# A change to a kernel

A Trainium2 kernel in Tile. Each change is traced through the code before it is run; then its result is given, and at the end why.

## The inputs

From the reference program:

~~~python
D_MODEL = 1024
BATCH = 1
SEQ = 1024
DEPTH = 1
N_META = 16
GRID_W = 64
HEAD_DIM = 128
N_Q_HEADS = 8
N_KV_HEADS = 2
Q_GROUP = N_Q_HEADS // N_KV_HEADS
Q_WIDTH = N_Q_HEADS * HEAD_DIM
KV_WIDTH = N_KV_HEADS * HEAD_DIM
RNN_WIDTH = D_MODEL
RNN_BLOCKS = 8
RNN_BLOCK = RNN_WIDTH // RNN_BLOCKS
CONV_W = 4
CONV_PAD_L = CONV_W // 2
CONV_PAD_R = CONV_W - 1 - CONV_PAD_L
RG_C = 8.0
ROPE_THETA = 10000.0
ROPE_AXIS_DIM = HEAD_DIM // 2
ROPE_PAIRS = ROPE_AXIS_DIM // 2
Q_BLOCK = 128
D_FF = ((8 * D_MODEL + 3 * 256 - 1) // (3 * 256)) * 256
IN_WIDTH = Q_WIDTH + 2 * KV_WIDTH + 2 * RNN_WIDTH + 2 * D_MODEL
EPS = 1e-6
kernel_name = 'hybrid_rglru_axial_gqa_encoder_block'
_drawn_inputs = setup_inputs
def setup_inputs(seed: int = 0) -> dict:
    key = jax.random.key(seed)
    ks = jax.random.split(key, 20)
    f32 = jnp.float32
    def nrm(k, shape, fan_in):
        return jax.random.normal(k, shape, f32) * (fan_in ** -0.5)
    x = jax.random.normal(ks[0], (BATCH, SEQ, D_MODEL), f32)
    meta_tokens = jax.random.normal(ks[1], (N_META, D_MODEL), f32)
    norm1_g = 1.0 + 0.05 * jax.random.normal(ks[2], (DEPTH, D_MODEL), f32)
    w_in = nrm(ks[3], (DEPTH, D_MODEL, IN_WIDTH), D_MODEL)
    conv_w = nrm(ks[4], (DEPTH, CONV_W, RNN_WIDTH), CONV_W)
    conv_b = 0.02 * jax.random.normal(ks[5], (DEPTH, RNN_WIDTH), f32)
    rg_wa = nrm(ks[6], (DEPTH, 2, RNN_BLOCKS, RNN_BLOCK, RNN_BLOCK), RNN_BLOCK)
    rg_ba = 0.02 * jax.random.normal(ks[7], (DEPTH, 2, RNN_WIDTH), f32)
    rg_wx = nrm(ks[8], (DEPTH, 2, RNN_BLOCKS, RNN_BLOCK, RNN_BLOCK), RNN_BLOCK)
    rg_bx = 0.02 * jax.random.normal(ks[9], (DEPTH, 2, RNN_WIDTH), f32)
    a_c = jax.random.uniform(ks[10], (DEPTH, 2, RNN_WIDTH), f32, 0.9, 0.999)
    s = a_c ** (1.0 / RG_C)
    rg_lambda = jnp.log(s) - jnp.log1p(-s)
    q_norm_g = 1.0 + 0.05 * jax.random.normal(ks[11], (DEPTH, HEAD_DIM), f32)
    k_norm_g = 1.0 + 0.05 * jax.random.normal(ks[12], (DEPTH, HEAD_DIM), f32)
    w_out = nrm(ks[13], (DEPTH, D_MODEL, D_MODEL), D_MODEL)
    norm2_g = 1.0 + 0.05 * jax.random.normal(ks[14], (DEPTH, D_MODEL), f32)
    w_ffn_in = nrm(ks[15], (DEPTH, D_MODEL, 2 * D_FF), D_MODEL)
    w_ffn_out = nrm(ks[16], (DEPTH, D_FF, D_MODEL), D_FF)
    return {'x': x, 'meta_tokens': meta_tokens, 'norm1_g': norm1_g, 'w_in': w_in,
            'conv_w': conv_w, 'conv_b': conv_b, 'rg_wa': rg_wa, 'rg_ba': rg_ba,
            'rg_wx': rg_wx, 'rg_bx': rg_bx, 'rg_lambda': rg_lambda,
            'q_norm_g': q_norm_g, 'k_norm_g': k_norm_g, 'w_out': w_out,
            'norm2_g': norm2_g, 'w_ffn_in': w_ffn_in, 'w_ffn_out': w_ffn_out}
def setup_inputs(seed=0):
    import zlib
    import numpy as np
    out = dict(_drawn_inputs(seed))
    spreads = {}
    factors = {'meta_tokens': 2.69, 'rg_ba': 41.979, 'rg_bx': 27.751, 'q_norm_g': 8.0, 'k_norm_g': 8.0}
    for name, (base, spread) in spreads.items():
        noise = np.random.default_rng([zlib.crc32(name.encode()), seed]).standard_normal(out[name].shape)
        drawn = base * np.exp(spread * noise) if base else spread * noise
        out[name] = __import__('jax').numpy.asarray(drawn.astype(out[name].dtype))
    for name, factor in factors.items():
        out[name] = (out[name] * factor).astype(out[name].dtype)
    return out
~~~

## The kernel

This version passes the check below. Parts that the changes do not touch are left out, as marked.

~~~python
import math
from contextlib import ExitStack
import concourse.bass as bass
import concourse.tile as tile
from concourse import mybir
from concourse._compat import with_exitstack
F32 = mybir.dt.float32
F32R = mybir.dt.float32r
F16 = mybir.dt.float16
BF16 = mybir.dt.bfloat16
AF = mybir.ActivationFunctionType
ALU = mybir.AluOpType
AX = mybir.AxisListType
ENG = mybir.EngineType
PSUM = bass.MemoryType.PSUM
D = 1024
T = 1024
NM = 16
NK = T + NM
HD = 128
NH = 8
NKV = 2
NB = 8
DFF = 2816
NF = DFF // 128
EPS = 1e-6
C0 = NM + 512
PG = 4 * C0
KC = 348
KLO = T + 128
KPAIR = KLO + T
COL_Q, COL_K, COL_XR, COL_GR, COL_GA, COL_GM = 0, 1024, 1536, 2560, 3584, 4608
N_PAGES = 15
N_T4 = 12
N_T2 = 10
N_EARLY = 3
@with_exitstack
def tile_hybrid_encoder_block(
    ctx: ExitStack,
    tc: tile.TileContext,
    x: bass.AP,
    meta_tokens: bass.AP,
    norm1_g: bass.AP,
    w_in: bass.AP,
    conv_w: bass.AP,
    conv_b: bass.AP,
    rg_wa: bass.AP,
    rg_ba: bass.AP,
    rg_wx: bass.AP,
    rg_bx: bass.AP,
    rg_lambda: bass.AP,
    q_norm_g: bass.AP,
    k_norm_g: bass.AP,
    w_out: bass.AP,
    norm2_g: bass.AP,
    w_ffn_in: bass.AP,
    w_ffn_out: bass.AP,
    ident_in: bass.AP,
    cos_in: bass.AP,
    sin_in: bass.AP,
    out: bass.AP,
):
    nc = tc.nc
    V, S, G, PE, SP = nc.vector, nc.scalar, nc.gpsimd, nc.tensor, nc.sync
    x = x[0]
    out = out[0]
    w_in = w_in[0]
    w_out = w_out[0]
    w_ffn_in = w_ffn_in[0]
    w_ffn_out = w_ffn_out[0]
    dram = ctx.enter_context(tc.tile_pool(name="dram", bufs=1, space=bass.MemoryType.DRAM))
    const = ctx.enter_context(tc.tile_pool(name="const", bufs=1))
    pages = ctx.enter_context(tc.tile_pool(name="pages", bufs=N_PAGES))
    small = ctx.enter_context(tc.tile_pool(name="small", bufs=4))
    rawp = ctx.enter_context(tc.tile_pool(name="rawp", bufs=3))
    small.tile([128, 24], F32, bufs=1, name="shift")
    def page(shape, dtype, name):
        return pages.tile(shape, dtype, tag="pg", name=name)
    def raw_tile(shape):
        return rawp.tile(shape, F32, tag="raw", name="raw")
    def f32(ap):
        return ap.bitcast(F32)
    def split(src, hi, lo, eng=None):
        S.activation(out=hi, in_=src, func=AF.Copy)
        (eng or V).tensor_tensor(out=lo, in0=src, in1=f32(hi), op=ALU.subtract)
    def mm3(ps, terms):
        n = len(terms)
        for k, (lh, ll, rh, rl) in enumerate(terms):
            PE.matmul(out=ps, lhsT=lh, rhs=rh, start=(k == 0), stop=False)
            PE.matmul(out=ps, lhsT=lh, rhs=rl, start=False, stop=False)
            PE.matmul(out=ps, lhsT=ll, rhs=rh, start=False, stop=(k == n - 1))
    ident = const.tile([128, 128], F32, name="ident")
    SP.dma_start(out=ident, in_=ident_in)
    ones = const.tile([1, 128], F32, name="ones")
    V.memset(ones, 1.0)
    mask = const.tile([1, 3 * KC - NK], F32, name="mask")
    V.memset(mask, -1e30)
    q_d = [dram.tile([HD, T], F32, name=f"q_d{h}") for h in range(NH)]
    rm_d = [dram.tile([128, T], F32, name=f"rm_d{b}") for b in range(NB)]
    mix_d = [dram.tile([4, 128, T], F32, name=f"mix_d{kh}") for kh in range(2)]
    def rstd(sq_sum, n, count, tag, scale=1.0):
        k = sq_sum.shape[1]
        v, sd, r, e = (small.tile([128, 4], F32, tag=tag + nm, name=tag + nm)[:n, :k] for nm in ("v", "s", "r", "e"))
        V.tensor_scalar(out=v, in0=sq_sum, scalar1=1.0 / count, scalar2=EPS, op0=ALU.mult, op1=ALU.add)
        S.activation(out=sd, in_=v, func=AF.Sqrt)
        V.reciprocal(out=r, in_=sd)
        V.tensor_tensor(out=e, in0=r, in1=r, op=ALU.mult)
        V.tensor_tensor(out=e, in0=e, in1=v, op=ALU.mult)
        V.tensor_scalar(out=e, in0=e, scalar1=-0.5 * scale, scalar2=1.5 * scale, op0=ALU.mult, op1=ALU.add)
        V.tensor_tensor(out=r, in0=r, in1=e, op=ALU.mult)
        return r
    def norm_rows(rows, n, gain, y):
        ss = small.tile([128, 1], F32, name="ss")
        S.activation(out=y, in_=rows, func=AF.Square, accum_out=ss[:n])
        r = rstd(ss[:n], n, D, "n")
        V.scalar_tensor_tensor(out=y, in0=rows, scalar=r, in1=gain[:n], op0=ALU.mult, op1=ALU.mult)
    def real(c):
        return NM if c == 0 else 0
    kv_pool = tc.tile_pool(name="kv", bufs=1)
    kvp = kv_pool.__enter__()
    kT = kvp.tile([128, 2, NKV, NK], F32R, name="kT")
    vt = kvp.tile([128, 9, 2, NKV * HD], F16, name="vt")
    undo = kvp.tile([128, 1], F32, name="undo")
    X = [[[None, None], [None, None]], [[None, None], [None, None]]]
# ... lines 125 to 128 left out
    def xs(hl, kk, c, a, b):
        return X[hl][kk // 4][c][:, kk % 4, a:b]
    psp = tc.tile_pool(name="ps0", bufs=1, space=PSUM)
    ps0 = psp.__enter__()
    def bank0(name):
        tag, bufs = ("bs", 4) if name in ("xT", "gate", "qTps") else ("bk", 4)
        return ps0.tile([128, 512], F32, tag=tag, bufs=bufs, name=name)
    def load_block(col, eng=None):
        raw = raw_tile([128, 8, 128])
        SP.dma_start(out=raw, in_=w_in[:, col:col + 128].rearrange("(k p) c -> p k c", p=128))
        w = page([128, 2, 8, 128], F32R, "wblk")
        split(raw, w[:, 0], w[:, 1], eng)
        return w
    def feat_project(ps, w, c, a, b):
        mm3(ps, [(w[:, 0, kk], w[:, 1, kk], xs(0, kk, c, a, b), xs(1, kk, c, a, b)) for kk in range(8)])
    REAL = [(0, NM, C0, 0), (1, 0, 512, 512)]
    ALL = [(0, 0, C0 // 2, 0), (0, C0 // 2, C0, C0 // 2), (1, 0, 512, C0)]
    def project(name, w, chunks):
        for c, a, e, o in chunks:
            ps = bank0(name)
            feat_project(ps[:, 0:e - a], w, c, a, e)
            yield ps[:, 0:e - a], o, e - a
    p1a_pool = tc.tile_pool(name="p1a", bufs=2)
    pa = p1a_pool.__enter__()
    g1b = pa.tile([128, D], F32, bufs=1, name="g1b")
    qgb = pa.tile([128, HD], F32, bufs=1, name="qgb")
    kgb = pa.tile([128, HD], F32, bufs=1, name="kgb")
    rope = page([128, 2, 8, HD], F32, "rope")
    cosT, sinT = rope[:, 0], rope[:, 1]
    vm = pa.tile([128, NKV * HD], F32, bufs=1, name="vm")
    xt = {}
    slots = []
    def load_x(t):
        if not slots:
            p = page([128, 2, D], F32, "xp")
            slots.extend([p[:, 0], p[:, 1]])
        d = slots.pop(0)
        if t == "m":
            xt[t] = d[:NM]
            SP.dma_start(out=xt[t], in_=meta_tokens)
        else:
            xt[t] = d
            SP.dma_start(out=d, in_=x[128 * t:128 * t + 128])
    def load_group(col, js=range(4), eng=None):
        gp = []
        for j in js:
            raw = raw_tile([128, 2, 512])
            SP.dma_start(out=raw, in_=w_in[256 * j:256 * j + 256, col:col + 512].rearrange("(k p) c -> p k c", p=128))
            w = page([128, 2, 2, 512], F32R, "wgrp")
            split(raw, w[:, :, 0], w[:, :, 1], eng)
            gp.append(w)
        return gp
    def norm1_rows(t):
        y = pa.tile([128, D], F32, name="y")
        n = NM if t == "m" else 128
        norm_rows(xt.pop(t), n, g1b, y[:n])
        return t, y
    def norm1_T(t, y):
        n, c, o = (NM, 0, 0) if t == "m" else (128, t // 4, real(t // 4) + 128 * (t % 4))
        for kh in range(2):
            ps = bank0("xT")
            for k in range(4):
                PE.transpose(out=ps[:, n * k:n * k + n], in_=y[:n, 512 * kh + 128 * k:512 * kh + 128 * k + 128], identity=ident[:n, :n])
            src = ps[:, 0:4 * n].rearrange("p (k t) -> p k t", k=4)
            split(src, X[0][kh][c][:, :, o:o + n], X[1][kh][c][:, :, o:o + n])
    def nat_project(ps, w, c, o):
        mm3(ps, [(xs(0, kk, c, o, o + 128), xs(1, kk, c, o, o + 128), w[kk // 2][:, kk % 2, 0], w[kk // 2][:, kk % 2, 1]) for kk in range(8)])
    def swap_terms(dst, src, sn, nh):
        s4 = src.rearrange("p h (a f i) -> p h a f i", a=2, f=2)
        d4 = dst.rearrange("p h (a f i) -> p h a f i", a=2, f=2)
        n4 = sn.rearrange("p (a f i) -> p a f i", a=2, f=2)
        for f in range(2):
            V.tensor_tensor(
                out=d4[:, :, :, f], in0=s4[:, :, :, 1 - f],
                in1=n4[:, :, f].unsqueeze(1).to_broadcast([128, nh, 2, 32]), op=ALU.mult,
            )
    def head_norm_rope(ps, n, nh, gain, t, scale):
        src = ps.rearrange("p (h d) -> p h d", h=nh)
        sq = pa.tile([128, HD], F32, name="sq")
        ss = small.tile([128, 4], F32, name="hs")
        for h in range(nh):
            S.activation(out=sq[:n], in_=src[:, h], func=AF.Square, accum_out=ss[:n, h:h + 1])
        r = rstd(ss[:n, :nh], n, HD, "h", scale)
        qn = pa.tile([128, 4, HD], F32, bufs=3, name="qn")
        for h in range(nh):
# ... lines 214 to 216 left out
        qs = pa.tile([128, 4, HD], F32, name="qs")
        swap_terms(qs[:, :nh], qn[:, :nh], sinT[:, t], nh)
        V.tensor_tensor(out=qn[:, :nh], in0=qn[:, :nh], in1=cosT[:, t].unsqueeze(1).to_broadcast([128, nh, HD]), op=ALU.mult)
        V.tensor_tensor(out=qn[:, :nh], in0=qn[:, :nh], in1=qs[:, :nh], op=ALU.add)
        return qn
    def emit_kv(t, w):
        c, o, n = (0, 0, NM) if t == "m" else (t // 4, real(t // 4) + 128 * (t % 4), 128)
        ps = bank0("kvps")
        nat_project(ps, w, c, o)
        if t == "m":
            S.activation(out=vm[:NM], in_=ps[:NM, 256:512], func=AF.Copy)
        else:
            S.activation(out=vf[:, t], in_=ps[:, 256:512], func=AF.Copy)
        return head_norm_rope(ps[:n, 0:256], n, NKV, kgb, t, 1.0)
    def emit_kT(t, kn):
        n, o = (NM, T) if t == "m" else (128, 128 * t)
        ps = bank0("kTps")
        for h in range(NKV):
            PE.transpose(out=ps[:, n * h:n * h + n], in_=kn[:n, h], identity=ident[:n, :n])
        split(ps[:, 0:NKV * n].rearrange("p (h t) -> p h t", h=NKV), kT[:, 0, :, o:o + n], kT[:, 1, :, o:o + n])
    def emit_q(t, w):
        ps = bank0("qps")
        nat_project(ps, w, t // 4, real(t // 4) + 128 * (t % 4))
        return head_norm_rope(ps, 128, 4, qgb, t, HD ** -0.5)
    def emit_qT(t, g, qn):
        ps = bank0("qTps")
        for h in range(4):
            PE.transpose(out=ps[:, 128 * h:128 * h + 128], in_=qn[:, h], identity=ident)
        st = pa.tile([128, 4, 128], F32, name="qst")
        S.activation(out=st, in_=ps.rearrange("p (h t) -> p h t", h=4), func=AF.Copy)
        for h in range(4):
            SP.dma_start(out=q_d[4 * g + h][:, 128 * t:128 * t + 128], in_=st[:, h])
    warm = small.tile([128, 1], F32, bufs=1, name="warm")
    V.memset(warm, 1.0)
    S.activation(out=warm, in_=warm, func=AF.Sqrt)
    load_x(0)
    SP.dma_start(out=g1b, in_=norm1_g.to_broadcast([128, D]))
    ys = [norm1_rows(0)]
    wkv = load_group(COL_K, [0])
    load_x(1)
    wkv += load_group(COL_K, [1], G)
    norm1_T(*ys.pop(0))
    ys.append(norm1_rows(1))
    wkv += load_group(COL_K, [2])
    wkv += load_group(COL_K, [3])
    norm1_T(*ys.pop(0))
    SP.dma_start(out=kgb, in_=k_norm_g.to_broadcast([128, HD]))
    SP.dma_start(out=cosT, in_=cos_in)
    SP.dma_start(out=sinT, in_=sin_in)
    SP.dma_start(out=qgb, in_=q_norm_g.to_broadcast([128, HD]))
    vf = pa.tile([128, 8, NKV * HD], F32, bufs=1, name="vf")
    ready = []
    def flush(lag):
        while len(ready) > lag:
            fn, *a = ready.pop(0)
            fn(*a)
    for t in list(range(8)) + ["m"]:
# ... lines 274 to 276 left out
        if t == 2:
            load_x("m")
            norm1_T(*norm1_rows("m"))
        ready.append((emit_kT, t, emit_kv(t, wkv)))
        flush(2)
    rows = pa.tile([88, 128], F32, bufs=1, name="rows")
    SP.dma_start(out=rows[0:16], in_=rg_ba[0].rearrange("r (b c) -> (r b) c", c=128))
    SP.dma_start(out=rows[16:32], in_=rg_bx[0].rearrange("r (b c) -> (r b) c", c=128))
    SP.dma_start(out=rows[32:48], in_=rg_lambda[0].rearrange("r (b c) -> (r b) c", c=128))
    SP.dma_start(out=rows[48:80], in_=conv_w[0].rearrange("j (b c) -> (j b) c", c=128))
    SP.dma_start(out=rows[80:88], in_=conv_b.rearrange("o (b c) -> (o b) c", c=128))
    cst = const.tile([128, 88], F32, name="cst")
    cL = const.tile([128, 16], F32, name="cL")
    ncL = const.tile([128, 16], F32, name="ncL")
    def emit_consts():
        ps = bank0("cps")
        PE.transpose(out=ps[:, 0:88], in_=rows, identity=ident[:88, :88])
        V.tensor_copy(out=cst, in_=ps[:, 0:88])
        lam = cst[:, 32:48]
        ng = const.tile([128, 16], F32, name="ng")
        z = const.tile([128, 16], F32, name="z")
        w = const.tile([128, 16], F32, name="lw")
        w2 = const.tile([128, 16], F32, name="lw2")
        acc = const.tile([128, 16], F32, name="lacc")
        V.tensor_scalar(out=ng, in0=lam, scalar1=-1.0, scalar2=None, op0=ALU.mult)
        V.tensor_tensor(out=z, in0=lam, in1=ng, op=ALU.min)
        S.activation(out=z, in_=z, func=AF.Exp)
        V.tensor_scalar(out=w, in0=z, scalar1=2.0, scalar2=None, op0=ALU.add)
        V.reciprocal(out=w, in_=w)
        V.tensor_tensor(out=w, in0=w, in1=z, op=ALU.mult)
        V.tensor_tensor(out=w2, in0=w, in1=w, op=ALU.mult)
        V.tensor_scalar(out=acc, in0=w2, scalar1=1.0 / 17, scalar2=1.0 / 15, op0=ALU.mult, op1=ALU.add)
# ... lines 309 to 311 left out
        V.tensor_tensor(out=acc, in0=acc, in1=w, op=ALU.mult)
        V.tensor_scalar(out=ng, in0=ng, scalar1=0.0, scalar2=None, op0=ALU.max)
        V.scalar_tensor_tensor(out=acc, in0=acc, scalar=2.0, in1=ng, op0=ALU.mult, op1=ALU.add)
        V.tensor_scalar(out=cL, in0=acc, scalar1=8.0, scalar2=None, op0=ALU.mult)
        V.tensor_scalar(out=ncL, in0=acc, scalar1=-8.0, scalar2=None, op0=ALU.mult)
    def emit_v():
        mx = small.tile([128, 2], F32, bufs=1, name="mx")
        V.memset(mx, 0.0)
        V.tensor_reduce(out=mx[:, 0:1], in_=vf, axis=AX.XY, op=ALU.max, apply_absolute_value=True)
        V.tensor_reduce(out=mx[:NM, 1:2], in_=vm[:NM], axis=AX.X, op=ALU.max, apply_absolute_value=True)
        m1 = small.tile([128, 1], F32, bufs=1, name="m1")
        V.tensor_tensor(out=m1, in0=mx[:, 0:1], in1=mx[:, 1:2], op=ALU.max)
        ma = small.tile([128, 1], F32, bufs=1, name="ma")
        G.partition_all_reduce(ma, m1, 128, bass.bass_isa.ReduceOp.absmax)
        V.tensor_scalar(out=ma, in0=ma, scalar1=1e-30, scalar2=None, op0=ALU.max)
        V.tensor_scalar(out=undo, in0=ma, scalar1=2.0 ** -29, scalar2=None, op0=ALU.mult)
        V.tensor_scalar(out=m1, in0=ma, scalar1=2.0 ** -14, scalar2=None, op0=ALU.mult)
        vsc = small.tile([128, 1], F32, bufs=1, name="vsc")
        V.reciprocal(out=vsc, in_=m1)
        V.memset(vt[:, 8], 0.0)
        S.activation(out=vt[:, 0:8, 0], in_=vf, func=AF.Copy, scale=vsc)
        V.scalar_tensor_tensor(out=vt[:, 0:8, 1], in0=vf, scalar=vsc, in1=vt[:, 0:8, 0], op0=ALU.mult, op1=ALU.subtract)
        for p in (0, 32):
            S.activation(out=vt[p:p + NM, 8, 0], in_=vm[:NM], func=AF.Copy, scale=vsc[:NM])
        V.scalar_tensor_tensor(out=vt[64:64 + NM, 8, 0], in0=vm[:NM], scalar=vsc[:NM], in1=vt[:NM, 8, 0], op0=ALU.mult, op1=ALU.subtract)
# ... lines 337 to 346 left out
    def next_block():
        while cols and len(loaded) < 3:
            loaded.append(load_block(cols.pop(0)))
        return loaded.pop(0)
# ... lines 351 to 353 left out
    p1b_pool = tc.tile_pool(name="p1b", bufs=1, reuse_waits="tile")
    pb = p1b_pool.__enter__()
    def load_gates(b):
        raw = pb.tile([128, 2, 2, 128], F32, name="graw")
        SP.dma_start(out=raw[:, :, 0], in_=rg_wa[0][:, b].rearrange("r c d -> c r d"))
        SP.dma_start(out=raw[:, :, 1], in_=rg_wx[0][:, b].rearrange("r c d -> c r d"))
        w = pb.tile([128, 2, 2, 2, 128], F32R, name="gw")
        split(raw, w[:, 0], w[:, 1])
        return w
    def xr_project(b, parts):
        xp = pb.tile([128, NK + 3], F32, name="xrp")
        G.memset(xp[:, 0:2], 0.0)
        G.memset(xp[:, NK + 2:NK + 3], 0.0)
        for ps, o, n in parts:
            S.activation(out=xp[:, 2 + o:2 + o + n], in_=ps, func=AF.Copy)
        xc = pb.tile([128, NK], F32, bufs=2, name="xc")
        S.activation(out=xc, in_=xp[:, 0:NK], func=AF.Identity, scale=cst[:, 48 + b:49 + b], bias=cst[:, 80 + b:81 + b])
# ... lines 371 to 374 left out
        xh = pb.tile([128, 2, NK], F32R, name="xch")
        split(xc, xh[:, 0], xh[:, 1])
        return xc, xh
    def gm_project(b, w):
        sg = pb.tile([128, T], F32, name="sg")
        for ps, o, n in project("gm", w, REAL):
            S.activation(out=sg[:, o:o + n], in_=ps, func=AF.Sigmoid)
        return sg
    def gr_project(b, w, sg, tg):
        for ps, o, n in project("gr", w, REAL):
            t = tg[:, o:o + n]
            S.activation(out=t, in_=ps, func=AF.Square)
            V.tensor_scalar(out=t, in0=t, scalar1=0.044715, scalar2=1.0, op0=ALU.mult, op1=ALU.add)
            V.tensor_tensor(out=t, in0=t, in1=ps, op=ALU.mult)
            S.activation(out=t, in_=t, func=AF.Tanh, scale=math.sqrt(2.0 / math.pi))
            V.scalar_tensor_tensor(out=t, in0=t, scalar=1.0, in1=ps, op0=ALU.add, op1=ALU.mult)
            V.scalar_tensor_tensor(out=t, in0=t, scalar=0.5, in1=sg[:, o:o + n], op0=ALU.mult, op1=ALU.mult)
            yield
    def gates(b, gw, xh):
        ri = []
        for r in range(2):
            p = page([128, 2, NK], F32, "ri")
            ri.append(p)
            for kind in range(2):
                wh, wl = gw[:, 0, r, kind], gw[:, 1, r, kind]
                bias = cst[:, 16 * kind + 8 * r + b:16 * kind + 8 * r + b + 1]
                for c, a, e, o in ALL if r == 0 else REAL:
                    ps = bank0("gate")[:, 0:e - a]
                    a = o if r == 0 else NM + o
                    e = a + ps.shape[1]
                    mm3(ps, [(wh, wl, xh[:, 0, a:e], xh[:, 1, a:e])])
                    S.activation(out=p[:, kind, a:e], in_=ps, func=AF.Sigmoid, bias=bias)
        return ri
    def decays(b, ri, xc):
        aa = page([128, 2, NK], F32, "aa")
        for r in range(2):
            p = ri[r]
            lo = 0 if r == 0 else NM
            rr, ii = p[:, 0, lo:NK], p[:, 1, lo:NK]
            a1, a2 = aa[:, r, lo:NK], pb.tile([128, NK], F32, name="a2")[:, lo:NK]
            cc = slice(8 * r + b, 8 * r + b + 1)
            S.activation(out=a1, in_=rr, func=AF.Exp, scale=ncL[:, cc])
            S.activation(out=a2, in_=a1, func=AF.Square)
            S.activation(out=rr, in_=rr, func=AF.Tanh, scale=cL[:, cc])
            V.scalar_tensor_tensor(out=rr, in0=a2, scalar=1.0, in1=rr, op0=ALU.add, op1=ALU.mult)
            V.tensor_tensor(out=ii, in0=ii, in1=xc[:, lo:NK], op=ALU.mult)
        return aa
    def scans(b, ri, aa, tg):
        for r in range(2):
            rr = ri[r][:, 0, (0 if r == 0 else NM):NK]
            S.activation(out=rr, in_=rr, func=AF.Sqrt)
        for r in range(2):
            p = ri[r]
            lo = 0 if r == 0 else NM
            rr, ii, a1 = p[:, 0, lo:NK], p[:, 1, lo:NK], aa[:, r, lo:NK]
            V.tensor_tensor(out=ii, in0=ii, in1=rr, op=ALU.mult)
# ... lines 431 to 434 left out
        V.tensor_tensor(out=hf, in0=hf, in1=hb, op=ALU.add)
        V.tensor_tensor(out=hf, in0=hf, in1=tg, op=ALU.mult)
        SP.dma_start(out=rm_d[b], in_=hf)
    def load_head(h):
        raw = raw_tile([128, T])
        SP.dma_start(out=raw, in_=q_d[h])
        q = page([128, 2, T], F32R, "qh")
        split(raw, q[:, 0], q[:, 1], G)
        return q
    gw = load_gates(0)
    conv = xr_project(0, xr0)
    for b in range(NB):
        sg = gm_project(b, next_block())
        tg = pb.tile([128, T], F32, name="tg")
        gr = gr_project(b, next_block(), sg, tg)
        next(gr)
        ri = gates(b, gw, conv[1])
        w = next_block()
        if b + 1 < NB:
            gw = load_gates(b + 1)
        next(gr)
        aa = decays(b, ri, conv[0])
        if b + 1 < NB:
            conv = xr_project(b + 1, project("xr", w, ALL))
        else:
            q = load_head(0)
        scans(b, ri, aa, tg)
    def gate(dst, ps):
        S.activation(out=dst, in_=ps, func=AF.Tanh, scale=0.5)
        G.tensor_scalar(out=dst, in0=dst, scalar1=1.0, scalar2=undo, op0=ALU.add, op1=ALU.mult)
    ga0 = page([128, 2, T], F32, "gar")
    SP.dma_start(out=ga0[:, 1], in_=rm_d[0])
    w_ga = next_block()
    for ps, o, n in project("ga", w, REAL):
# ... lines 469 to 471 left out
    p2_pool = tc.tile_pool(name="p2", bufs=2, reuse_waits="tile")
    p2 = p2_pool.__enter__()
    psp = tc.tile_pool(name="ps2", bufs=1, space=PSUM, reuse_waits="tile")
    ps2 = psp.__enter__()
    def fill_bank(name):
        return ps2.tile([128, 512], F32, tag="fill", bufs=2, name=name)
    SB = [ps2.tile([128, 3, 512], F32, name=f"S{i}") for i in range(2)]
    PP = [p2.tile([128, KPAIR], F16, bufs=1, name=f"PP{i}") for i in range(4)]
# ... lines 480 to 482 left out
    PT = {}
    def emit_scores(h, i, q):
# ... lines 485 to 489 left out
        if n < 2:
            PE.matmul(out=s[:, 2, NK - 2 * KC:KC], lhsT=ones, rhs=mask, start=True, stop=True)
        for j in range(3):
            a, e = KC * j, min(KC * j + KC, NK)
            qs = slice(128 * i, 128 * i + 128)
            mm3(s[:, j, 0:e - a], [(q[:, 0, qs], q[:, 1, qs], kT[:, 0, kv, a:e], kT[:, 1, kv, a:e])])
        nm = small.tile([128, 1], F32, name="nm")
        V.tensor_reduce(out=nm, in_=s[:, :, 0:KC], axis=AX.XY, op=ALU.max, negate=True)
        p = p2.tile([128, 3, KC], F32, name="p")
        den = small.tile([128, 1], F32, name="den")
        S.activation(out=p, in_=s[:, :, 0:KC], func=AF.Exp, bias=nm, accum_out=den)
        r = small.tile([128, 1], F32, name="pr")
        V.tensor_scalar(out=den, in0=den, scalar1=2.0 ** -14, scalar2=None, op0=ALU.mult)
        V.reciprocal(out=r, in_=den)
        pf = p.rearrange("p j k -> p (j k)")[:, 0:NK]
        S.activation(out=pair[:, 0:NK], in_=pf, func=AF.Copy, scale=r)
        S.activation(out=pair[:, T + 64:T + 64 + NM], in_=pf[:, T:NK], func=AF.Copy, scale=r)
        for a, e, o in ((0, T, KLO), (T, NK, T + 32)):
            V.scalar_tensor_tensor(out=pair[:, o:o + e - a], in0=pf[:, a:e], scalar=r, in1=pair[:, a:e], op0=ALU.mult, op1=ALU.subtract)
        if i % 2 == 0:
            PT[h, i // 2] = p2.tile([128, 17, 256], F16, name="PT")
# ... lines 511 to 513 left out
    def emit_pv(h, u, gar):
        kv = h // 4
        pt = PT.pop((h, u))
        ps = fill_bank("pv")[:, 0:256]
        vs = slice(HD * kv, HD * kv + HD)
        terms = [(j, 0, j) for j in range(9)] + [(j, 0, 9 + j) for j in range(8)] + [(j, 1, j) for j in range(8)]
        for n, (j, hl, m) in enumerate(terms):
            PE.matmul(out=ps, lhsT=vt[:, j, hl, vs], rhs=pt[:, m], start=(n == 0), stop=(n == len(terms) - 1))
        c = slice(256 * u, 256 * u + 256)
        V.tensor_tensor(out=gar[:, 0, c], in0=gar[:, 0, c], in1=ps, op=ALU.mult)
        G.tensor_tensor(out=gar[:, 1, c], in0=gar[:, 0, c], in1=gar[:, 1, c], op=ALU.add)
# ... lines 525 to 527 left out
        if h < NH - 1 or u == 3:
            SP.dma_start(out=mix_d[h // 4][h % 4, :, cs], in_=gar[:, 1, cs])
        else:
            split(gar[:, 1, cs], M[0][1][0][:, 3], M[1][1][0][:, 3])
    def load_gar(h):
        g = page([128, 2, T], F32, "gar")
        SP.dma_start(out=g[:, 1], in_=rm_d[h])
        return g
    def ga_steps(w, gar):
        for c in range(2):
            ps = fill_bank("gap")
            a = real(c)
            for k4 in range(4):
                for kk in (2 * k4, 2 * k4 + 1):
                    lh, ll, rh, rl = w[:, 0, kk], w[:, 1, kk], xs(0, kk, c, a, a + 512), xs(1, kk, c, a, a + 512)
                    PE.matmul(out=ps, lhsT=lh, rhs=rh, start=(kk == 0), stop=False)
                    PE.matmul(out=ps, lhsT=lh, rhs=rl, start=False, stop=False)
                    PE.matmul(out=ps, lhsT=ll, rhs=rh, start=False, stop=(kk == 7))
                if k4 == 3:
                    gate(gar[:, 0, 512 * c:512 * c + 512], ps)
                yield
    M = [[[None, None], [None, None]], [[None, None], [None, None]]]
    def load_mix(kh, c, eng=None):
        for hl in range(2):
            M[hl][kh][c] = page([128, 4, 512], F32R, f"M{hl}{kh}{c}")
        for k in range(0, 4, 2):
            n = 1 if kh and not c and k else 2
            raw = raw_tile([128, 2, 512])[:, 0:n]
            SP.dma_start(out=raw, in_=mix_d[kh][k:k + n, :, 512 * c:512 * c + 512].rearrange("h d t -> d h t"))
            split(raw, M[0][kh][c][:, k:k + n], M[1][kh][c][:, k:k + n], eng)
    wo = {}
    def load_wout(j, n):
        raw = raw_tile([128, 2, 512])
        SP.dma_start(out=raw, in_=w_out[256 * j:256 * j + 256, 512 * n:512 * n + 512].rearrange("(k p) c -> p k c", p=128))
        wo[j, n] = page([128, 2, 2, 512], F32R, "wo")
        split(raw, wo[j, n][:, :, 0], wo[j, n][:, :, 1], G)
    hres = {}
    def load_h(c, alloc, js=range(2)):
        for j in js:
            p = alloc([128, 2, D], F32, "h")
            for i in range(2):
                t = 4 * c + 2 * j + i
                hres[t] = p[:, i]
                SP.dma_start(out=hres[t], in_=x[128 * t:128 * t + 128])
    def out_half(t, n, kh, ps):
        c, o = t // 4, 128 * (t % 4)
        for j in range(2):
            w = wo[2 * kh + j, n]
            for k in range(2):
                lh, ll = (M[hl][kh][c][:, 2 * j + k, o:o + 128] for hl in range(2))
                PE.matmul(out=ps, lhsT=lh, rhs=w[:, k, 0], start=(j == 0 and k == 0), stop=False)
                PE.matmul(out=ps, lhsT=lh, rhs=w[:, k, 1], start=False, stop=False)
                PE.matmul(out=ps, lhsT=ll, rhs=w[:, k, 0], start=False, stop=(j == 1 and k == 1))
            if j == 1:
                hs = hres[t][:, 512 * n:512 * n + 512]
                V.tensor_tensor(out=hs, in0=hs, in1=ps, op=ALU.add)
            yield
    def out_steps():
        for n in range(2):
            for t in range(4):
                yield from out_half(t, n, 0, fill_bank("oph"))
    pend = []
    gar = {0: ga0, 1: load_gar(1)}
# ... lines 591 to 602 left out
    for h in range(NH):
        for i in range(8):
# ... lines 605 to 615 left out
                steps = out_steps()
            if i % 2 == 1:
                if len(pend) > 1:
                    u = pend.pop(0)
                    emit_pv(*u, gar[u[0]])
                pend.append((h, i // 2))
            for _ in range(2 if h == 0 and i < 3 else 1):
                next(steps, None)
        q = q_n
    for _ in steps:
        pass
    load_mix(0, 1)
    for k in range(4):
        if k % 2 == 0 and pend:
            u = pend.pop(0)
            emit_pv(*u, gar[u[0]])
        for _ in out_half(k, 0, 1, SB[k // 3][:, k % 3]):
            pass
    load_mix(1, 1)
    p2_pool.__exit__(None, None, None)
    psp.__exit__(None, None, None)
    kv_pool.__exit__(None, None, None)
    p3_pool = tc.tile_pool(name="p3", bufs=1, reuse_waits="tile")
    p3 = p3_pool.__enter__()
    psp = tc.tile_pool(name="ps3", bufs=1, space=PSUM, reuse_waits="tile")
    ps3 = psp.__enter__()
    def bank(name):
        return ps3.tile([128, 512], F32, tag="bk", bufs=8, name=name)
    def t4(shape, dtype, name):
        return p3.tile(shape, dtype, tag="t4", bufs=N_T4, name=name)
    def t2(name):
        return p3.tile([128, 512], F32, tag="t2", bufs=N_T2, name=name)
    g2b = t4([128, D], F32, "g2b")
    SP.dma_start(out=g2b, in_=norm2_g.to_broadcast([128, D]))
    HB = {}
    def hb(name):
        if name not in HB:
            HB[name] = [page([128, 4, 512], F32R, f"{name}{hl}") for hl in range(2)]
        return HB[name]
    h_d = [dram.tile([128, D], F32, name=f"h_d{t}") for t in range(8)]
    def norm2_rows(t):
        y = t4([128, D], F32, "y2")
        norm_rows(hres[t], 128, g2b, y)
        SP.dma_start(out=h_d[t], in_=hres[t])
        return y
    def hn_T(t, y):
        ps = []
        for kh in range(2):
            p = bank("hT")
            for k in range(4):
                kk = 4 * kh + k
                PE.transpose(out=p[:, 128 * k:128 * k + 128], in_=y[:, 128 * kk:128 * kk + 128], identity=ident)
            ps.append(p.rearrange("p (k t) -> p k t", k=4))
        return ps
    def put(nm, t, src, eng=None):
        o = slice(128 * (t % 4), 128 * (t % 4) + 128)
        hi, lo = hb(nm)
        split(src, hi[:, :, o], lo[:, :, o], eng)
    def norm2_lower(t, y):
        for nm, p in zip(("B11", "B21"), hn_T(t, y)):
            put(nm, t, p)
    def norm2_upper(t, y):
        b12, b22 = hn_T(t, y)
        o = slice(128 * (t % 4), 128 * (t % 4) + 128)
        def tmp(name):
            return t2(name).rearrange("p (k t) -> p k t", k=4)
        def whole(nm):
            b = tmp("whole")
            hi, lo = hb(nm)
            G.tensor_tensor(out=b, in0=f32(hi)[:, :, o], in1=f32(lo)[:, :, o], op=ALU.add)
            return b
        c1, c4 = whole("B11"), whole("B21")
        c22 = tmp("c22")
        S.activation(out=c22, in_=b22, func=AF.Copy)
        V.tensor_tensor(out=c1, in0=b12, in1=c1, op=ALU.subtract)
        c2 = tmp("c2")
        V.tensor_tensor(out=c2, in0=c22, in1=c1, op=ALU.subtract)
        c3 = tmp("c3")
        V.tensor_tensor(out=c3, in0=c22, in1=b12, op=ALU.subtract)
        G.tensor_tensor(out=c4, in0=c4, in1=c2, op=ALU.subtract)
        put("T2", t, c2)
        put("T3", t, c3)
        yield
        put("T1", t, c1)
        put("T4", t, c4, G)
        put("B22", t, c22)
    def out_tile(t, n, kh):
        for _ in out_half(t, n, kh, bank("ops")):
            pass
    for t in range(4, 8):
        hres[t] = t4([128, D], F32, "h")
        SP.dma_start(out=hres[t], in_=x[128 * t:128 * t + 128])
    ys = {}
    for t in range(4):
        out_tile(t, 1, 1)
        ys[t] = norm2_rows(t)
    for t in range(4, 8):
        out_tile(t, 0, 0)
    W = {}
    NFP = NF // 2
    act_d = [dram.tile([7, 128, 512], F32, name=f"act_d{j}") for j in range(NFP)]
    wot_d = [dram.tile([4, 128, 512], F32, name=f"wot_d{j}") for j in range(NFP)]
    def wsplit(f, nm, src, eng=None):
        w = t4([128, 2, 512], F32R, "w" + nm)
        split(src, w[:, 0], w[:, 1], eng)
        W[f, nm] = w
    def load_win(col):
        r = raw_tile([128, 8, 128])
        SP.dma_start(out=r, in_=w_ffn_in[:, col:col + 128].rearrange("(k p) c -> p k c", p=128))
        r = r.rearrange("p k c -> p (k c)")
        return r[:, 0:512], r[:, 512:1024]
    def prep_early(f):
        for nm, a in zip(("A11", "A12"), load_win(128 * f)):
            wsplit(f, nm, a, G)
    def prep(f):
        a11, a12 = load_win(128 * f)
        a21, a22 = load_win(DFF + 128 * f)
        if f >= N_EARLY:
            wsplit(f, "A11", a11)
            yield
            wsplit(f, "A12", a12)
            yield
        s1 = t2("s1")
        V.tensor_tensor(out=s1, in0=a21, in1=a22, op=ALU.add)
        s2 = t2("s2")
        V.tensor_tensor(out=s2, in0=s1, in1=a11, op=ALU.subtract)
        wsplit(f, "S2", s2)
        yield
        s3 = t2("s3")
        V.tensor_tensor(out=s3, in0=a11, in1=a21, op=ALU.subtract)
        wsplit(f, "S3", s3)
        yield
        wsplit(f, "S1", s1)
        yield
        wsplit(f, "A22", a22)
        yield
        s4 = t2("s4")
        V.tensor_tensor(out=s4, in0=a12, in1=s2, op=ALU.subtract)
        wsplit(f, "S4", s4)
        yield
    def product(f, wn, bn):
        ps = bank(wn + bn)
        w, (bh, bl) = W.pop((f, wn)), hb(bn)
        for k in range(4):
            lh, ll = (w[:, hl, 128 * k:128 * k + 128] for hl in range(2))
            PE.matmul(out=ps, lhsT=lh, rhs=bh[:, k], start=k == 0, stop=False)
            PE.matmul(out=ps, lhsT=lh, rhs=bl[:, k], start=False, stop=False)
            PE.matmul(out=ps, lhsT=ll, rhs=bh[:, k], start=False, stop=k == 3)
        return ps
    def add(o, a, b):
        V.tensor_tensor(out=o, in0=a, in1=b, op=ALU.add)
    act = {}
    stores = []
    p1s = {}
    def early(f):
        ps = product(f, "A11", "B11")
        p1s[f] = t2("p1")
        S.activation(out=p1s[f], in_=ps, func=AF.Copy)
        yield
        ps = product(f, "A12", "B21")
        act[f] = t4([128, 2, 512], F32, "act")
        add(act[f][:, 0], p1s[f], ps)
        S.activation(out=act[f][:, 0], in_=act[f][:, 0], func=AF.Silu)
        yield
    def ffn_in(f):
        if f not in act:
            yield from early(f)
        ps = product(f, "S2", "T2")
        u2 = p1s.pop(f)
        add(u2, u2, ps)
        yield
        ps = product(f, "S3", "T3")
        u3 = t2("u3")
        add(u3, u2, ps)
        yield
        ps = product(f, "S1", "T1")
        c22 = t2("c22f")
        add(c22, u3, ps)
        add(u2, u2, ps)
        yield
        ps = product(f, "A22", "T4")
        add(u3, u3, ps)
        V.tensor_tensor(out=act[f][:, 0], in0=act[f][:, 0], in1=u3, op=ALU.mult)
        yield
        ps = product(f, "S4", "B22")
        add(u2, u2, ps)
        S.activation(out=act[f][:, 1], in_=u2, func=AF.Silu)
        V.tensor_tensor(out=act[f][:, 1], in0=act[f][:, 1], in1=c22, op=ALU.mult)
        yield
    def flush_stores():
        while stores:
            d, s = stores.pop(0)
            SP.dma_start(out=d, in_=s)
    def act_sums(j):
        p, q = act.pop(2 * j), act.pop(2 * j + 1)
        s = [t2("as") for _ in range(4)]
        G.tensor_tensor(out=s[0], in0=p[:, 1], in1=q[:, 1], op=ALU.add)
        G.tensor_tensor(out=s[1], in0=s[0], in1=p[:, 0], op=ALU.subtract)
        G.tensor_tensor(out=s[2], in0=p[:, 0], in1=p[:, 1], op=ALU.subtract)
        G.tensor_tensor(out=s[3], in0=q[:, 0], in1=s[1], op=ALU.subtract)
        stores.extend((act_d[j][i], a) for i, a in enumerate((p[:, 0], q[:, 0], q[:, 1], *s)))
    def wout_sums(j):
        r = []
        for f in (2 * j, 2 * j + 1):
            w = raw_tile([128, D])
            SP.dma_start(out=w, in_=w_ffn_out[128 * f:128 * f + 128])
            r += [w[:, 0:512], w[:, 512:1024]]
        s = [t2("bs") for _ in range(4)]
        G.tensor_tensor(out=s[0], in0=r[1], in1=r[0], op=ALU.subtract)
        G.tensor_tensor(out=s[1], in0=r[3], in1=s[0], op=ALU.subtract)
        G.tensor_tensor(out=s[2], in0=r[3], in1=r[1], op=ALU.subtract)
        G.tensor_tensor(out=s[3], in0=r[2], in1=s[1], op=ALU.subtract)
        stores.extend((wot_d[j][i], a) for i, a in enumerate(s))
    preps = {}
    def step_prep(f, n=1):
        if f >= NF:
            return
        if f not in preps:
            preps[f] = prep(f)
        for _ in range(n):
            next(preps[f], None)
    for t in range(4):
        out_tile(4 + t, 1, 0)
        norm2_lower(t, ys.pop(t))
    upper = {}
    for t in range(4, 8):
        for n in range(2):
            out_tile(t, n, 1)
        ys[t] = norm2_rows(t)
        if t < 6:
            prep_early(t - 4)
        else:
            upper[t - 2] = norm2_upper(t - 2, ys.pop(t - 2))
            next(upper[t - 2])
    def run(g):
        for _ in g:
            pass
    run(early(0))
    prep_early(2)
    run(upper[4])
    upper[6] = norm2_upper(6, ys.pop(6))
    next(upper[6])
    run(upper[5])
    run(early(1))
    step_prep(0, 1)
    run(upper[6])
    upper[7] = norm2_upper(7, ys.pop(7))
    next(upper[7])
    run(early(2))
    step_prep(0, 1)
    run(upper[7])
    step_prep(0, 5)
    for f in range(NF):
        for n, _ in enumerate(ffn_in(f)):
            step_prep(f + 1)
            if n == 3:
                flush_stores()
        step_prep(f + 1, 7)
        if f % 2:
            act_sums(f // 2)
        else:
            wout_sums(f // 2)
    flush_stores()
    AS = {"A11": 0, "A12": 1, "A22": 2, "S1": 3, "S2": 4, "S3": 5, "S4": 6}
    BS = {"T1": 0, "T2": 1, "T3": 2, "T4": 3}
    def load_pair(an, bn, j):
        r = t4([128, 2, 512], F32, "pr")
        SP.dma_start(out=r[:, 0], in_=act_d[j][AS[an]])
        if bn in BS:
            src = wot_d[j][BS[bn]]
        else:
            f, n = 2 * j + (bn[1] == "2"), int(bn[2] == "2")
            src = w_ffn_out[128 * f:128 * f + 128, 512 * n:512 * n + 512]
        SP.dma_start(out=r[:, 1], in_=src)
        w = page([128, 2, 2, 512], F32R, "pw")
        split(r, w[:, 0], w[:, 1])
        return w
    seq = [("A11", "B11"), ("S2", "T2"), ("A12", "B21"), ("S3", "T3"), ("S1", "T1"), ("A22", "T4"), ("S4", "B22")]
    chunks = [(i, j) for i in range(7) for j in range(NFP)]
    pairs = {}
    AHEAD = 6
    P1, U2, U3, HX = {}, {}, {}, {}
    def load_hx(q):
        hx = page([128, 4, 512], F32, "hx")
        for t in range(4):
            HX[q, t] = hx[:, t]
            SP.dma_start(out=HX[q, t], in_=h_d[4 * (q // 2) + t][:, 512 * (q % 2):512 * (q % 2) + 512])
    def store_out(q, t, src):
        r = 128 * (4 * (q // 2) + t)
        SP.dma_start(out=out[r:r + 128, 512 * (q % 2):512 * (q % 2) + 512], in_=src)
    for c in chunks[:AHEAD]:
        pairs[c] = load_pair(*seq[c[0]][:2], c[1])
    for n, (i, j) in enumerate(chunks):
        if n + AHEAD < len(chunks):
            c = chunks[n + AHEAD]
            pairs[c] = load_pair(*seq[c[0]][:2], c[1])
        w = pairs.pop((i, j))
        if j == 0:
            banks = [bank("po") for _ in range(4)]
# ... lines 915 to 918 left out
        for t in range(4):
            lh, ll = (w[:, hl, 0, 128 * t:128 * t + 128] for hl in range(2))
            PE.matmul(out=banks[t], lhsT=lh, rhs=w[:, 0, 1], start=j == 0, stop=False)
            PE.matmul(out=banks[t], lhsT=lh, rhs=w[:, 1, 1], start=False, stop=False)
            PE.matmul(out=banks[t], lhsT=ll, rhs=w[:, 0, 1], start=False, stop=j == NFP - 1)
        q = {2: 0, 4: 3, 5: 2, 6: 1}.get(i)
        if j == 2 and q is not None:
            load_hx(q)
            if i == 5:
# ... lines 928 to 932 left out
        if j == NFP - 1:
            for t in range(4):
                ps = banks[t]
                if i == 0:
                    S.activation(out=p1[:, t], in_=ps, func=AF.Copy)
                elif i == 1:
                    u2 = page([128, 4, 512], F32, "u2o") if t == 0 else u2
                    add(u2[:, t], p1[:, t], ps)
                elif i == 2:
# ... lines 942 to 945 left out
                elif i == 4:
                    add(HX[q, t], HX[q, t], u3[:, t])
                    add(HX[q, t], HX[q, t], ps)
                    add(u2[:, t], u2[:, t], ps)
                else:
                    add(HX[q, t], HX[q, t], ps)
                if q is not None:
                    store_out(q, t, HX[q, t])
    p3_pool.__exit__(None, None, None)
    psp.__exit__(None, None, None)
_INS = [
# ... lines 957 to 959 left out
_OUTS = [((1, 1024, 1024), "float32")]
# ... lines 961 to 974 left out
def kernel(**inputs):
# ... lines 976 to 982 left out
    for name, a in [(n, inputs[n]) for n in _INS] + list(_constants().items()):
        a = _np.ascontiguousarray(a)
        arrays[f"in_{name}_dram"] = a
        args.append(nc.dram_tensor(f"in_{name}_dram", a.shape, _mybir.dt.from_np(a.dtype), kind="ExternalInput").ap())
    for i, (shape, dtype) in enumerate(_OUTS):
        dt = _mybir.dt.from_np(_np.dtype(dtype))
        args.append(nc.dram_tensor(f"out_{i}_dram", shape, dt, kind="ExternalOutput").ap())
# ... lines 990 to 995 left out
~~~

## The check

Each version is built for the chip and then run in the instruction-level simulator with its race detector on. The run must end, and the outputs must be finite and agree with the reference within bounds. A version can fail by a data race, a semaphore race, a deadlock, NaN or inf, wrong values, a read of memory that it has not written, or a refusal by the build. The simulator fills memory that was never written with NaN and refuses most reads of bytes that still belong to an earlier tile. Tile gives a tile its slot at its first write; tiles of one tag take their slots in the order in which the code first writes them, while other ready work may be reordered; a deadlock over slots is found when the kernel is built.

## Change 1, to the kernel above

~~~diff
--- before.py
+++ after.py
@@ -33,7 +33,7 @@
 N_PAGES = 15
 N_T4 = 12
 N_T2 = 10
-N_EARLY = 3
+N_EARLY = 4
 @with_exitstack
 def tile_hybrid_encoder_block(
     ctx: ExitStack,
@@ -658,6 +658,23 @@
         norm_rows(hres[t], 128, g2b, y)
         SP.dma_start(out=h_d[t], in_=hres[t])
         return y
+    def norm2_steps(t, ys):
+        ys[t] = y = t4([128, D], F32, "y2")
+        ss = small.tile([128, 1], F32, name="ss")
+        S.activation(out=y, in_=hres[t], func=AF.Square, accum_out=ss)
+        yield
+        v, sd, r, e = (small.tile([128, 4], F32, tag="n" + nm, name="n" + nm)[:, 0:1] for nm in ("v", "s", "r", "e"))
+        V.tensor_scalar(out=v, in0=ss, scalar1=1.0 / D, scalar2=EPS, op0=ALU.mult, op1=ALU.add)
+        S.activation(out=sd, in_=v, func=AF.Sqrt)
+        yield
+        V.reciprocal(out=r, in_=sd)
+        V.tensor_tensor(out=e, in0=r, in1=r, op=ALU.mult)
+        V.tensor_tensor(out=e, in0=e, in1=v, op=ALU.mult)
+        V.tensor_scalar(out=e, in0=e, scalar1=-0.5, scalar2=1.5, op0=ALU.mult, op1=ALU.add)
+        V.tensor_tensor(out=r, in0=r, in1=e, op=ALU.mult)
+        V.scalar_tensor_tensor(out=y, in0=hres[t], scalar=r, in1=g2b, op0=ALU.mult, op1=ALU.mult)
+        SP.dma_start(out=h_d[t], in_=hres[t])
+        yield
     def hn_T(t, y):
         ps = []
         for kh in range(2):
@@ -674,17 +691,20 @@
     def norm2_lower(t, y):
         for nm, p in zip(("B11", "B21"), hn_T(t, y)):
             put(nm, t, p)
-    def norm2_upper(t, y):
-        b12, b22 = hn_T(t, y)
+    def tmp(name):
+        return t2(name).rearrange("p (k t) -> p k t", k=4)
+    def wholes(t):
         o = slice(128 * (t % 4), 128 * (t % 4) + 128)
-        def tmp(name):
-            return t2(name).rearrange("p (k t) -> p k t", k=4)
-        def whole(nm):
+        r = []
+        for nm in ("B11", "B21"):
             b = tmp("whole")
             hi, lo = hb(nm)
             G.tensor_tensor(out=b, in0=f32(hi)[:, :, o], in1=f32(lo)[:, :, o], op=ALU.add)
-            return b
-        c1, c4 = whole("B11"), whole("B21")
+            r.append(b)
+        return r
+    def norm2_upper(t, bb, ps):
+        b12, b22 = ps
+        c1, c4 = bb
         c22 = tmp("c22")
         S.activation(out=c22, in_=b22, func=AF.Copy)
         V.tensor_tensor(out=c1, in0=b12, in1=c1, op=ALU.subtract)
@@ -692,13 +712,16 @@
         V.tensor_tensor(out=c2, in0=c22, in1=c1, op=ALU.subtract)
         c3 = tmp("c3")
         V.tensor_tensor(out=c3, in0=c22, in1=b12, op=ALU.subtract)
-        G.tensor_tensor(out=c4, in0=c4, in1=c2, op=ALU.subtract)
         put("T2", t, c2)
         put("T3", t, c3)
+        G.tensor_tensor(out=c4, in0=c4, in1=c2, op=ALU.subtract)
         yield
         put("T1", t, c1)
+        yield
         put("T4", t, c4, G)
-        put("B22", t, c22)
+        yield
+        put("B22", t, c22, G)
+        yield
     def out_tile(t, n, kh):
         for _ in out_half(t, n, kh, bank("ops")):
             pass
@@ -724,9 +747,10 @@
         SP.dma_start(out=r, in_=w_ffn_in[:, col:col + 128].rearrange("(k p) c -> p k c", p=128))
         r = r.rearrange("p k c -> p (k c)")
         return r[:, 0:512], r[:, 512:1024]
-    def prep_early(f):
+    def prep_early(f, eng=None):
         for nm, a in zip(("A11", "A12"), load_win(128 * f)):
-            wsplit(f, nm, a, G)
+            wsplit(f, nm, a, eng)
+            yield
     def prep(f):
         a11, a12 = load_win(128 * f)
         a21, a22 = load_win(DFF + 128 * f)
@@ -834,37 +858,64 @@
             preps[f] = prep(f)
         for _ in range(n):
             next(preps[f], None)
-    for t in range(4):
-        out_tile(4 + t, 1, 0)
-        norm2_lower(t, ys.pop(t))
-    upper = {}
-    for t in range(4, 8):
-        for n in range(2):
-            out_tile(t, n, 1)
-        ys[t] = norm2_rows(t)
-        if t < 6:
-            prep_early(t - 4)
-        else:
-            upper[t - 2] = norm2_upper(t - 2, ys.pop(t - 2))
-            next(upper[t - 2])
-    def run(g):
-        for _ in g:
-            pass
-    run(early(0))
-    prep_early(2)
-    run(upper[4])
-    upper[6] = norm2_upper(6, ys.pop(6))
-    next(upper[6])
-    run(upper[5])
-    run(early(1))
-    step_prep(0, 1)
-    run(upper[6])
-    upper[7] = norm2_upper(7, ys.pop(7))
-    next(upper[7])
-    run(early(2))
-    step_prep(0, 1)
-    run(upper[7])
-    step_prep(0, 5)
+    def run(g, n=99):
+        for _ in range(n):
+            if next(g, g) is g:
+                break
+    with tc.manual_schedule(engines={ENG.PE, ENG.DVE, ENG.Activation, ENG.Pool}):
+        for t in range(4):
+            out_tile(4 + t, 1, 0)
+            norm2_lower(t, ys.pop(t))
+        up, bb, rows = {}, {}, {}
+        for t in (4, 5):
+            for n in range(2):
+                out_tile(t, n, 1)
+            run(norm2_steps(t, ys))
+            run(prep_early(t - 4, G))
+        for t in (6, 7):
+            bb[t - 2] = wholes(t - 2)
+            out_tile(t, 0, 1)
+            up[t - 2] = norm2_upper(t - 2, bb[t - 2], hn_T(t - 2, ys.pop(t - 2)))
+            run(up[t - 2], 1)
+            out_tile(t, 1, 1)
+            rows[t] = norm2_steps(t, ys)
+            if t == 6:
+                run(rows[t])
+        bb[6] = wholes(6)
+        e = [early(f) for f in range(N_EARLY)]
+        run(rows[7], 1)
+        run(e[0], 1)
+        run(up[4], 1)
+        run(rows[7], 1)
+        run(up[5], 1)
+        run(up[4], 1)
+        run(rows[7], 1)
+        ps6 = hn_T(6, ys.pop(6))
+        run(e[0])
+        run(up[4])
+        up[6] = norm2_upper(6, bb[6], ps6)
+        run(up[6], 1)
+        bb[7] = wholes(7)
+        run(prep_early(2, G))
+        ps7 = hn_T(7, ys.pop(7))
+        run(e[1], 1)
+        run(up[6], 1)
+        run(up[5])
+        up[7] = norm2_upper(7, bb[7], ps7)
+        run(up[7], 1)
+        run(e[1])
+        run(up[7], 1)
+        run(prep_early(3))
+        step_prep(0, 1)
+        run(e[2], 1)
+        run(up[6])
+        run(e[2])
+        step_prep(0, 1)
+        run(up[7])
+        run(e[3], 1)
+        step_prep(0, 2)
+        run(e[3])
+        step_prep(0, 1)
     for f in range(NF):
         for n, _ in enumerate(ffn_in(f)):
             step_prep(f + 1)
~~~

### Trace

1. Hunks in order.
 - `N_EARLY = 4`: one more hidden block gets its A11/A12 products early, so one more `p1` tile (tag t2) and `act` tile (tag t4).
 - `norm2_steps`: `norm_rows`, `rstd` and the `h_d` store as a three-part generator; tags ss, nv, ns, nr, ne, t4.
 - `tmp` and `wholes` are hoisted; `norm2_upper(t, bb, ps)` now receives its sums and PSUM tiles, the `c4` subtraction moves below two `put` calls, yields are added, and B22's low part goes to Pool.
 - `prep_early` becomes a generator with `eng`.
 - The driver is rewritten inside `tc.manual_schedule` over PE, DVE, Activation and Pool; `run` gets a count.

2. `norm2_steps`. Are the numbers the same? v = ss/D + EPS, Sqrt, reciprocal, one Newton step with -0.5 and 1.5 (the old `scale` was 1.0), then `y = hres[t] * r * g2b`. The `[:, 0:1]` slice matches the old `[:n, :k]` with n=128, k=1. `accum_out=ss` has the form of `accum_out=den`. All operands are in SBUF. Tags and shapes equal those of `rstd`, so `small` does not grow, and at most two sets are open against 4 bufs.

3. `run`: `next(g, g) is g` holds only at exhaustion, since a bare `yield` gives None. `run(rows[7], 1)` occurs three times: Square, then v and Sqrt, then the rest. `hn_T(7, ys.pop(7))` comes after the third. `ys[6]` is written by `run(rows[t])` at t=6, ahead of `hn_T(6, ...)`. `ys[4]` and `ys[5]` come from the full runs at t=4 and 5, and are popped at t=6 and 7.

4. `norm2_upper` coverage: are all four parts run for each t?
 - up[4]: one in the loop, two singles, then `run(up[4])`.
 - up[5]: one, one single, then `run`.
 - up[6]: one, one, `run`.
 - up[7]: one, one, `run`.
 So T1 to T4 and B22 are full over all 512 columns before `ffn_in(0)`. B11 and B21 are complete after the first loop, before any `wholes` or `early`. W for f = 0 and 1 is written in the t=4,5 loop, f=2 before `run(e[2], 1)`, and f=3 before `run(e[3], 1)`. `step_prep(0, ...)` totals 1+1+2+1 = 5 parts: S2, S3, S1, A22, S4, all that `prep` yields for f < 4. No product reads a missing key.

5. The `c4` move: `put("T2", t, c2)` only reads c2, and `c4 - c2` still precedes `put("T4", ...)`. `split(..., G)` on c22 has SBUF source and destination, so Pool never touches PSUM. The reused name `rows` was read by `emit_consts`; its call is not printed, but `cst` from it is read by `xr_project` and `gates` far earlier, so the rebinding comes after its use.

6. t2 slots (10) in the manual region, in program order. wholes(4) 2; up4 adds three = 5, back to 3; wholes(5) 5; up5 8, back to 6; wholes(6) 8; p1_0 9. T1 of 4, T1 of 5, T4 of 4 and B22 of 4 free four: 5. up6 8, back to 6; wholes(7) 8; p1_1 9; T1 of 6 gives 8; T4 and B22 of 5 give 6; up7 9, back to 7; T1 of 7 gives 6. s1 and s2 8; p1_2 9; `run(up[6])` 7; s3 8, back to 7; `run(up[7])` 5; p1_3 6; S1 frees s1: 5; s4 6, ending at the four p1 tiles. The peak is 9, so fixed engine order finds a slot each time.

7. t4 slots (12). Entering: g2b, h4 to h7, y0 to y3 = 9. After the lower halves 5. y4 6, h4 out after its store 5, A-pair 7; y5 8, 7; A-pair 9. y4 out 8; y6 9; h6 out 8; y5 out 7; y7 8. Later acts replace A tiles; before the main loop there are 4 acts and 5 W tiles = 9. In the main loop each product pops its W tile before the next `wsplit`; at f=2 acts 0 to 3 with 5 W tiles again make 9.

8. Pages (15). At `norm2_lower(0)`: six wo pages, four M pages for c=1, four for B11 and B21 = 14. After the first loop wo[0,1], wo[1,1] and M[*][0][1] go: 10. T2 and T3 now appear before `out_tile(6, 1, 1)`: 14. T1 follows `out_tile(7, 1, 1)`, when the last wo and M pages are dead: B, T2, T3 = 8, then 10, 12, 14. Within 15.

9. PSUM: ps3 has 8 banks under "bk". ps6 (2) is held across the A12 product; ps7 (2) across e[1]'s first. At most four are live. Each bank carries one accumulation group or plain transposes, so the rule on two open groups sharing a zero region, which the Trainium skill gives under PSUM, is not met.

10. Main loop, t2 with four early blocks. Is 10 still enough? After f=0: p1_1 to p1_3 = 3, `wout_sums(0)` adds four bs: 7. At f=1, n=0: `prep(2)` (2 < N_EARLY) writes s1 and s2: 9. n=1: u3 10, then s3 is the eleventh. With three early blocks the same point is exactly 10.
 What releases a slot? s1 leaves only at S1, after s3. The bs tiles leave by `flush_stores`, printed at n == 3, later in the code than s3. Those stores depend only on Pool sums whose slots already exist, and on `wot_d`. They are SP DMAs, and this loop stands outside the manual region, so ready work may pass the blocked s3. The raw loads ahead of them fit: `wout_sums` holds two of 3 raw slots and frees them with its sums. This costs a stall, not a cycle. At f=2: four as, p1_2, p1_3, s1, s2, u3, s3 = 10. At f=3 `prep(4)` spends its first two parts on A11 and A12, so fewer are live.

11. Raw slots in the region: one per `prep_early`, and two for `prep(0)`, one held to S4 and one to A22, with no third load between. Fits 3.

12. Ordering of memory: every access goes through tiles and tracked dependencies; no hand-made semaphore is added. Program order satisfies every read after its write, so fixing four engines in that order adds no cycle among the data dependencies; waits for slots are a separate matter. The `h_d` stores sit on SP, outside the set, and the only data they wait on is hres. Whether `manual_schedule` accepts this use cannot be read from the printed lines; `ENG` is defined in the passing code.

13. Weighing: values, shapes and pool counts close. The riskiest new access is the first write of s3 in `prep(2)` during `ffn_in(1)`, an eleventh t2 tile, closed by the `flush_stores` DMAs being ready independently of it. If the scheduler held those stores back, the build would report a deadlock. The forecast is a pass, with that as the main doubt.

Verdict before the run: it passes the check (chance of passing: 77 in 100).

### Result

The version passed the check. It also gave the right result on a Trainium2 chip.

## Why change 1 passed

A near version deadlocked:

~~~text
DeadlockException: Deadlock detected!
Tile raw_8315 (needed by I-8316, InstDMACopy from kernel.py::747) is waiting for a slot of tag 'raw' (without tag= or offset=, a tile's tag is its name) of pool 'rawp' (bufs=3); all of that tag's slots are held by raw_8232, raw_8305, raw_8313.
Tile c3_8225 (needed by I-8226, InstTensorTensor from kernel.py::714) is waiting for a slot of tag 't2' of pool 'p3' (bufs=10); all of that tag's slots are held by c22_8045, c22_8119, c22_8220, c2_8223, p1_8165, whole_8093, whole_8145, whole_8147, whole_8200, whole_8202.
If the tiles on a line above must be live at the same time, raise bufs= for their tag or give some of them another tag.
[cut]
~~~

From that version to this one:

~~~diff
--- before.py
+++ after.py
@@ -892,10 +892,10 @@
         run(rows[7], 1)
         ps6 = hn_T(6, ys.pop(6))
-        bb[7] = wholes(7)
         run(e[0])
+        run(up[4])
         up[6] = norm2_upper(6, bb[6], ps6)
         run(up[6], 1)
+        bb[7] = wholes(7)
         run(prep_early(2, G))
-        run(up[4])
         ps7 = hn_T(7, ys.pop(7))
         run(e[1], 1)
~~~

The tight place is the `t2` pool of ten slots inside `tc.manual_schedule`, where DVE, Activation and Pool follow the written order. A tile written earlier in that order must be finished with before a later one needs its slot.

In this version `run(up[4])` stands before `run(up[6], 1)`, and `bb[7] = wholes(7)` after it. Five slots are held when `up[6]` starts: c4 and c22 of block 5, the two `whole` tiles of block 6, and p1 of block 0. c22, c2 and c3 make eight.

In the near version `bb[7]` came first and `run(up[4])` after `prep_early(2, G)`. Its message lists ten holders: `c22_8045` (block 4), `c22_8119` and `whole_8093` (block 5), `whole_8145` and `whole_8147` (likely block 6), `whole_8200` and `whole_8202` (likely block 7), `p1_8165`, `c22_8220` and `c2_8223`. `c3_8225` is the eleventh.

`c22_8045` is freed only by `put("B22", t, c22, G)`. Its Activation copy stands behind the T3 split, which needs c3, so the wait closes on itself. The waiting `raw_8315` follows from this.

Either move alone would leave at most ten by this count; not run. The rule comes from the code's fixed order and the message.

The trace in hindsight. Step 6 decided it: it counted `t2` in program order to a peak of 9, with "B22 of 4" freed ahead of up6 and `wholes(7)` after, which are the two moved lines. Recounting steps 6, 7, 8 and 10 gives the same numbers. The pass settles the doubt of step 10: the eleventh `t2` tile, s3 in `ffn_in(1)`, does not deadlock the build. It also settles step 12's open question, since the builder accepts this use of `manual_schedule`; that step could not be decided from printed lines.

To carry over. When a change fixes engine order with `tc.manual_schedule`, count each tag's live tiles against `bufs` in written order, and check that every tile's last reader stands before the first write that needs its slot.
